# A change to a kernel

A Trainium2 kernel in raw Bass. Each change is traced through the code before it is run; then its result is given, and at the end why.

## The inputs

From the reference program:

~~~python
D_MODEL = 1024
BATCH = 1
SEQ = 1024
DEPTH = 1
DEC_BATCH = 8
DEC_SEQ = 8
PAST_LEN = 2048
PAGE_SIZE = 128
HEAD_DIM = 64
H_DIFF = 4
H_SB = 8
DIFF_W = H_DIFF * 2 * HEAD_DIM
SB_W = H_SB * HEAD_DIM
MIX_W = DIFF_W + SB_W
N_BUCKETS = 32
MAX_DISTANCE = 128
N_GROUPS = 4
EXPERTS_PER_GROUP = 4
TOP_K_INNER = 2
D_EXPERT = 256
Q_BLOCK = 128
NORM_EPS = 1e-6
SUBLN_EPS = 1e-5
kernel_name = 'hymba_diffattn_stickbreak_hmoe_step'
_drawn_inputs = setup_inputs
def setup_inputs(seed: int = 0) -> dict:
    key = jax.random.key(seed)
    ks = jax.random.split(key, 24)
    n_pages = PAST_LEN // PAGE_SIZE
    n_pool = (DEC_BATCH * n_pages * 5) // 4
    nrm = lambda k, s, sc: jax.random.normal(k, s, jnp.float32) * sc
    page_table = jax.random.permutation(ks[0], n_pool)[:DEC_BATCH * n_pages].reshape(DEC_BATCH, n_pages).astype(jnp.int32)
    return {
        'x_prompt': nrm(ks[1], (BATCH, SEQ, D_MODEL), 1.0),
        'x_sample': nrm(ks[2], (DEC_BATCH, DEC_SEQ, D_MODEL), 1.0),
        'cache_kv_diff': nrm(ks[3], (n_pool, PAGE_SIZE, DEPTH, 2, H_DIFF, 2 * HEAD_DIM), 1.0),
        'cache_kv_sb': nrm(ks[4], (n_pool, PAGE_SIZE, DEPTH, 2, H_SB, HEAD_DIM), 1.0),
        'page_table': page_table,
        'rel_bias': nrm(ks[5], (N_BUCKETS, H_DIFF), 0.5),
        'g_mix': 1.0 + nrm(ks[6], (DEPTH, D_MODEL), 0.02),
        'w_in': nrm(ks[7], (DEPTH, D_MODEL, 3 * MIX_W), D_MODEL ** -0.5),
        'lambda_q1': nrm(ks[8], (DEPTH, HEAD_DIM), 0.1),
        'lambda_k1': nrm(ks[9], (DEPTH, HEAD_DIM), 0.1),
        'lambda_q2': nrm(ks[10], (DEPTH, HEAD_DIM), 0.1),
        'lambda_k2': nrm(ks[11], (DEPTH, HEAD_DIM), 0.1),
        'subln_g': 1.0 + nrm(ks[12], (DEPTH, 2 * HEAD_DIM), 0.02),
        'w_out': nrm(ks[13], (DEPTH, MIX_W, D_MODEL), MIX_W ** -0.5),
        'g_ffn': 1.0 + nrm(ks[14], (DEPTH, D_MODEL), 0.02),
        'w_group': nrm(ks[15], (DEPTH, D_MODEL, N_GROUPS), D_MODEL ** -0.5),
        'b_group': nrm(ks[16], (DEPTH, N_GROUPS), 0.01),
        'w_erouter': nrm(ks[17], (DEPTH, D_MODEL, N_GROUPS, EXPERTS_PER_GROUP), D_MODEL ** -0.5),
        'b_erouter': nrm(ks[18], (DEPTH, N_GROUPS, EXPERTS_PER_GROUP), 0.01),
        'w_gate': nrm(ks[19], (DEPTH, N_GROUPS, EXPERTS_PER_GROUP, D_MODEL, D_EXPERT), D_MODEL ** -0.5),
        'w_up': nrm(ks[20], (DEPTH, N_GROUPS, EXPERTS_PER_GROUP, D_MODEL, D_EXPERT), D_MODEL ** -0.5),
        'w_down': nrm(ks[21], (DEPTH, N_GROUPS, EXPERTS_PER_GROUP, D_EXPERT, D_MODEL), D_EXPERT ** -0.5),
        'g_final': 1.0 + nrm(ks[22], (D_MODEL,), 0.02),
    }
def setup_inputs(seed=0):
    import zlib
    import numpy as np
    out = dict(_drawn_inputs(seed))
    spreads = {}
    factors = {'lambda_k1': 6.469,
     'lambda_q2': 6.595,
     'subln_g': 10.841,
     'b_group': 19.628,
     'b_erouter': 27.828,
     'g_final': 7.972,
     'g_ffn': 3.515}
    for name, (base, spread) in spreads.items():
        noise = np.random.default_rng([zlib.crc32(name.encode()), seed]).standard_normal(out[name].shape)
        drawn = base * np.exp(spread * noise) if base else spread * noise
        out[name] = __import__('jax').numpy.asarray(drawn.astype(out[name].dtype))
    for name, factor in factors.items():
        out[name] = (out[name] * factor).astype(out[name].dtype)
    return out
~~~

## The kernel

This version passes the check below. Parts that the changes do not touch are left out, as marked.

~~~python
import math
from contextlib import ExitStack
import numpy as np
import concourse.bass as bass
from concourse import mybir
from concourse.alu_op_type import AluOpType as ALU
ACT = mybir.ActivationFunctionType
AX = mybir.AxisListType
F32 = mybir.dt.float32
I32 = mybir.dt.int32
F32R = mybir.dt.float32r
D_MODEL = 1024
# ... lines 13 to 40 left out
W_AHEAD = 2
ROW_PLACES = 3
MOE_TILES = (TOP_K * (SEQ + N_SAMPLE) + N_EXPERTS * (P - 1)) // P
# ... lines 44 to 66 left out
    before, t.held = t.held, ExitStack()
    make(*args)
    before.close()
def clear_left(pool, t):
    for one in t.left:
        pool.sem_clear(one)
# ... lines 73 to 87 left out
def project(nc, t):
    with ExitStack() as ctx:
        sems = []
        def sb(name, shape, dt=F32):
            return ctx.enter_context(nc.sbuf_tensor(name, shape, dt))
        def ps(name, shape):
            return ctx.enter_context(nc.psum_tensor(name, shape, F32))
        def sem(name):
            sems.append(t.held.enter_context(nc.semaphore(name)))
            return sems[-1]
# ... lines 98 to 138 left out
        tables = Tables(nc, ctx, sems, t, [xT_ps[:, n, :] for n in range(2)], by_distance)
        def last_of(g):
            return number[of_group[g][-1]] + 1
        with nc.Block() as block:
# ... lines 143 to 352 left out
            def _(act):
                with nc.allow_non_contiguous_dma(reason="one small vector"):
# ... lines 355 to 423 left out
        t.left = sems
def table_places(nc, ctx, t):
    def keep(name, shape, dt=F32):
        return ctx.enter_context(nc.sbuf_tensor(name, shape, dt))
# ... lines 428 to 433 left out
class Tables:
    def __init__(self, nc, ctx, sems, t, banks, by_distance):
        def sb(name, shape, dt=F32):
            return ctx.enter_context(nc.sbuf_tensor(name, shape, dt))
        def sem(name):
            sems.append(t.held.enter_context(nc.semaphore(name)))
            return sems[-1]
# ... lines 441 to 449 left out
        self.halves = sb("map_of_halves", [P, 2])
# ... lines 451 to 456 left out
    def loads(self, sp):
# ... lines 458 to 465 left out
        sp.dma_start(self.halves[:, :], t.half_map).then_inc(self.lam_loaded, 16)
# ... lines 467 to 508 left out
    def rest(self, dve):
# ... lines 510 to 515 left out
        dve.scalar_tensor_tensor(t.row_factor[:, :], self.halves[:, 1:2], t.neg_lambda[:, 0:1], self.halves[:, 0:1],
# ... lines 517 to 675 left out
    name, it, s = use
# ... lines 677 to 687 left out
def attention(nc, t, kind):
    with ExitStack() as ctx:
        sems = []
        def sb(name, shape, dt=F32):
            return ctx.enter_context(nc.sbuf_tensor(f"{name}_{kind}", shape, dt))
        def ps(name, shape):
            return ctx.enter_context(nc.psum_tensor(f"{name}_{kind}", shape, F32))
        def sem(name):
            sems.append(t.held.enter_context(nc.semaphore(f"{name}_{kind}")))
            return sems[-1]
# ... lines 698 to 1292 left out
        if kind == STICK:
            sems += t.page_loaded + t.qk_loaded + t.v_loaded + t.oT_stored + [t.near_stick_loaded]
            sems += t.rows_stored + t.qkT_stored
        t.left = sems
# ... lines 1297 to 1308 left out
def mix_out(nc, t):
    with ExitStack() as ctx:
        sems = []
        def sb(name, shape, dt=F32):
            return ctx.enter_context(nc.sbuf_tensor(name, shape, dt))
        def ps(name, shape):
            return ctx.enter_context(nc.psum_tensor(name, shape, F32))
        def sem(name):
            sems.append(t.held.enter_context(nc.semaphore(name)))
            return sems[-1]
# ... lines 1319 to 1346 left out
        x1_stored, h_stored = t.x1_stored, t.h_stored
# ... lines 1348 to 1370 left out
        with nc.Block() as block:
            @block.sync
            def _(sp):
# ... lines 1374 to 1402 left out
                for n in range(TILES):
                    load_o(n + O_PLACES)
                    sp.wait_ge(x1_done, 2 * n + 2)
                    sp.dma_start(t.x1[n * P:(n + 1) * P, :], x1[:, n % 2, :]).then_inc(x1_stored[n % 2], 16)
                    load_x(n + 2)
                    sp.wait_ge(h_done, n + 1)
                    sp.dma_start(t.h2[n * P:(n + 1) * P, :], h[:, n % 2, :]).then_inc(h_stored[n % 2], 16)
# ... lines 1410 to 1484 left out
            def _(dve):
# ... lines 1486 to 1492 left out
                def residual(n, c):
                    m = 2 * n + c
                    cols = slice(c * BANK, (c + 1) * BANK)
                    if c == 0:
                        dve.wait_ge(x_loaded[n % 2], 16 * (n // 2 + 1))
                        if n >= 2:
                            dve.wait_ge(x1_stored[n % 2], 16 * (n // 2))
# ... lines 1500 to 1510 left out
                def h_rows(n):
# ... lines 1512 to 1515 left out
                    if n >= 2:
                        dve.wait_ge(h_stored[n % 2], 16 * (n // 2))
# ... lines 1518 to 1644 left out
        t.left = sems + t.w_out_loaded + t.oT_loaded
def route_constants(nc, ctx, t):
    def keep(name, shape, dt=F32):
        return ctx.enter_context(nc.sbuf_tensor(name, shape, dt, side="right"))
    t.rank = keep("first_wins", [P, TILES, N_GROUPS])
    t.spare = keep("spare_slots", [P, TILES])
    t.before = keep("before_less_one", [P, P])
# ... lines 1652 to 1655 left out
    t.x1_stored = [ctx.enter_context(nc.semaphore(f"x1_stored{u}")) for u in range(2)]
    t.h_stored = [ctx.enter_context(nc.semaphore(f"h2_stored{u}")) for u in range(2)]
# ... lines 1658 to 1664 left out
def expert_places(nc, ctx, t):
    def keep(name, shape, dt=F32):
        return ctx.enter_context(nc.sbuf_tensor(name, shape, dt))
# ... lines 1668 to 1680 left out
    t.x1_loaded = [ctx.enter_context(nc.semaphore(f"x1_loaded{n}")) for n in range(TILES)]
    t.g_final_loaded = ctx.enter_context(nc.semaphore("g_final_loaded"))
    t.w_ahead = [ctx.enter_context(nc.semaphore(f"expert_ahead{n}")) for n in range(W_AHEAD)]
    t.added = ctx.enter_context(nc.semaphore("expert_rows_added"))
    t.rows_loaded = [ctx.enter_context(nc.semaphore(f"slot_rows_loaded{n}")) for n in range(ROW_PLACES)]
def place_ahead(e):
    return (e + 1) % W_PLACES
def load_ahead(engine, t, e):
    n = place_ahead(e)
    for c, w in enumerate((t.w_gate, t.w_up)):
        engine.dma_start(t.w_gu[:, n, c, :, :], w[e].rearrange("(p k) n -> p k n", p=P)).then_inc(t.w_ahead[e], 16)
    engine.dma_start(t.w_dn[:, n, :, :], t.w_down[e].rearrange("(k p) n -> p k n", p=P)).then_inc(t.w_ahead[e], 16)
def gather_rows(pool, t, tile):
    pool.indirect_dma_start(t.slot_rows[:, tile % ROW_PLACES, :], None, t.h2[:, :],
                            bass.IndirectOffsetOnAxis(ap=t.slot_tok[:, tile:tile + 1], axis=0))\
        .then_inc(t.rows_loaded[tile % ROW_PLACES], 16)
def route(nc, t):
    with ExitStack() as ctx:
        sems = []
        def sb(name, shape, dt=F32):
            return ctx.enter_context(nc.sbuf_tensor(name, shape, dt))
        def sem(name):
            sems.append(t.held.enter_context(nc.semaphore(name)))
            return sems[-1]
        G, J, E = N_GROUPS, PER_GROUP, N_EXPERTS
# ... lines 1706 to 1712 left out
        one = sb("one_hot", [P, 2, TILES, J])
# ... lines 1714 to 1756 left out
        with nc.Block() as block:
            @block.vector
            def _(dve):
# ... lines 1760 to 1783 left out
                first_max(el[:, :, :], top[:, 0, :, :], one[:, 0, :, :])
                link(dve.scalar_tensor_tensor(el[:, :, :], one[:, 0, :, :], NEG, el[:, :, :], ALU.mult, ALU.add))
                link(dve.tensor_reduce(top[:, 1, :, :], el[:, :, :], axis=AX.X, op=ALU.max))
                first_max(el[:, :, :], top[:, 1, :, :], one[:, 1, :, :])
                link(dve.tensor_tensor(top[:, 2, :, :], top[:, 1, :, :], top[:, 0, :, :], ALU.subtract))
                t.n_wdiff = done[0]
                for k in range(TOP_K):
                    link(dve.tensor_tensor(hot[:, k, :, :, :], wide(one[:, k, :, :].unsqueeze(2), S4),
# ... lines 1792 to 1873 left out
            def _(sp):
                for u in range(2):
                    sp.wait_ge(t.x1_stored[u], 16 * len(range(u, TILES, 2)))
                    sp.wait_ge(t.h_stored[u], 16 * len(range(u, TILES, 2)))
# ... lines 1878 to 1887 left out
                for n in range(PAIRS):
                    if n % PLACE_CHUNK == 0:
                        pe.wait_ge(step, t.n_place[n // PLACE_CHUNK])
                    at = slice(COL_TILE * (n % LANES), COL_TILE * (n % LANES + 1))
                    last = pe.matmul(lane_ps[at, 0:P], tile_token[:, n, :], place[:, n, :], start=(n < LANES),
                                     stop=(n + LANES >= PAIRS))
                last.then_inc(laid, 1)
                pe.wait_ge(step, t.n_te)
                pe.transpose(te_ps[0:1, 0:P], te[:, :], t.ident[:, :]).then_inc(te_turned, 1)
                pe.wait_ge(lanes_kept, 1)
                pe.matmul(tok_ps[:, 0:COL_TILE], lanes[:, :], t.sums_of_parts[:, :], start=True, stop=True)\
                  .then_inc(placed, 1)
                pe.wait_ge(step, t.n_tile_gate)
                for n in range(PAIRS):
                    at = slice(COL_TILE * (n % LANES), COL_TILE * (n % LANES + 1))
                    last = pe.matmul(gate_lane_ps[at, 0:P], tile_gate[:, n, :], place[:, n, :], start=(n < LANES),
                                     stop=(n + LANES >= PAIRS))
                last.then_inc(gates_laid, 1)
                pe.wait_ge(gate_lanes_kept, 1)
                pe.matmul(gate_ps[:, 0:COL_TILE], gate_lanes[:, :], t.sums_of_parts[:, :], start=True, stop=True)\
                  .then_inc(gates_placed, 1)
            @block.scalar
            def _(act):
                act.wait_ge(step, t.n_gdiff)
                act.activation(g_exp[:, :, :], g_exp[:, :, :], ACT.Exp).then_inc(gexp, 1)
                act.wait_ge(step, t.n_wdiff)
                act.activation(top[:, 2, :, :], top[:, 2, :, :], ACT.Exp).then_inc(wexp, 1)
                act.wait_ge(laid, 1)
                act.activation(lanes[:, :], lane_ps[:, 0:P], ACT.Copy).then_inc(lanes_kept, 1)
                act.wait_ge(gates_laid, 1)
                act.activation(gate_lanes[:, :], gate_lane_ps[:, 0:P], ACT.Copy).then_inc(gate_lanes_kept, 1)
                act.wait_ge(gates_placed, 1)
                act.activation(t.slot_gate[:, :], gate_ps[:, 0:MOE_TILES], ACT.Copy)
            @block.gpsimd
            def _(pool):
                clear_left(pool, t)
                for u in range(2):
                    pool.wait_ge(t.h_stored[u], 16 * len(range(u, TILES, 2)))
                    pool.wait_ge(t.x1_stored[u], 16 * len(range(u, TILES, 2)))
                pool.wait_ge(step, t.n_slot_tok)
                gather_rows(pool, t, 0)
        t.left = sems + [t.route_loaded]
def load_final_inputs(engine, t):
    engine.dma_start(t.g_final_row, t.g_final.partition_broadcast(P)).then_inc(t.g_final_loaded, 16)
    for n in range(TILES):
        engine.dma_start(t.x1_rows[:, n, :], t.x1[n * P:(n + 1) * P, :]).then_inc(t.x1_loaded[n], 16)
def experts(nc, t):
    with ExitStack() as ctx:
        sems = []
        def sb(name, shape, dt=F32):
            return ctx.enter_context(nc.sbuf_tensor(name, shape, dt))
        def ps(name, shape):
            return ctx.enter_context(nc.psum_tensor(name, shape, F32))
        def sem(name):
            sems.append(t.held.enter_context(nc.semaphore(name)))
            return sems[-1]
        class TileCount:
            def __init__(self, name, per):
                self.sem, self.per = sem(name), per
            def reached(self, engine, tile, k=0):
                if tile >= 0:
                    engine.wait_ge(self.sem, tile * self.per + k + 1)
        w_gu, w_dn, rows, rows_loaded = t.w_gu, t.w_dn, t.slot_rows, t.rows_loaded
        gu_split = t.gu_split
        xT = sb("slot_rows_T", [P, 2, 2, KC, P], F32R)
        gate = sb("silu_gate", [P, 2, D_EXPERT])
        act_rows = sb("expert_act", [P, 2, D_EXPERT])
        aT = sb("expert_act_T", [P, 2, FK, P])
        y = sb("expert_out", [P, 2, D_MODEL])
        gu_ps = ps("gate_up_ps", [P, 2, GU])
        xT_ps = ps("slot_rows_T_ps", [P, 2, BANK])
        aT_ps = ps("act_T_ps", [P, BANK])
        y_ps = ps("expert_out_ps", [P, 2, BANK])
        gu_loaded = [sem(f"w_gate_up_loaded{n}") for n in range(W_PLACES)]
        dn_loaded = [sem(f"w_down_loaded{n}") for n in range(W_PLACES)]
        xT_done, xT_hi, xT_kept = TileCount("xT_in_psum", 2), TileCount("xT_hi_kept", 2), TileCount("xT_kept", 2)
        gu_hi, gu_lo = TileCount("w_gate_up_hi", 2), TileCount("w_gate_up_lo", 2)
        gu_done, silu = TileCount("gate_up_in_psum", 1), TileCount("silu_done", 1)
        a_done, aT_done = TileCount("act_done", 1), TileCount("aT_in_psum", 1)
        aT_kept = TileCount("aT_kept", 1)
# ... lines 1968 to 1973 stand in the diff
        out_stored = sem("out_stored")
# ... lines 1975 to 1980 stand in the diff
            return engine.value_load(t.tile_place[0:1, tile:tile + 1], min_val=0, max_val=W_PLACES - 1)
        PRODUCTS = ((0, 0), (1, 0), (0, 1))
        with nc.Block() as block:
            @block.sync
            def _(sp):
                for tile in range(MOE_TILES):
                    e = sp.value_load(t.tile_expert[0:1, tile:tile + 1], min_val=0, max_val=N_EXPERTS - 1)
                    load = sp.value_load(t.tile_load[0:1, tile:tile + 1], min_val=0, max_val=1)
                    at = place(sp, tile)
                    if tile < W_AHEAD:
                        sp.wait_ge(t.w_ahead[tile], 48)
                    gu_lo.reached(sp, tile - W_PLACES, 1)
                    if tile == W_PLACES:
                        gu_done.reached(sp, 0)
                    own_wait(sp, t)
                    for n, w in enumerate((t.w_gate, t.w_up)):
                        sp.dma_start(w_gu[:, bass.ds(at, 1), n, :, :].rearrange("p a k n -> p (a k) n"),
                                     w[bass.ds(e, 1), :, :].rearrange("e (p k) n -> p (e k) n", p=P),
                                     cond=load).then_inc(gu_loaded[tile % W_PLACES], 16)
                    y_done.reached(sp, tile - W_PLACES, 1)
                    own_wait(sp, t)
                    sp.dma_start(w_dn[:, bass.ds(at, 1), :, :].rearrange("p a k n -> p (a k) n"),
                                 t.w_down[bass.ds(e, 1), :, :].rearrange("e (k p) n -> p (e k) n", p=P),
                                 cond=load).then_inc(dn_loaded[tile % W_PLACES], 16)
                wanted = sp.value_load(t.adds_wanted[0:1, 0:1], min_val=16 * N_EXPERTS, max_val=16 * MOE_TILES)
                sp.wait_ge(t.added, wanted)
                load_final_inputs(sp, t)
                for n in range(TILES):
                    sp.wait_ge(normed, n + 1)
                    sp.dma_start(t.y[n * P:n * P + live(n), :], x[0:live(n), n, :]).then_inc(out_stored, 16)
                sp.wait_ge(out_stored, 16 * TILES)
            @block.gpsimd
            def _(pool):
                for tile in range(1, ROW_PLACES):
                    gather_rows(pool, t, tile)
                pool.memset(eps[:, 0:1], NORM_EPS).then_inc(eps_ready, 1)
                clear_left(pool, t)
                def add_rows(tile):
                    for c in range(2):
                        y_kept[c].reached(pool, tile)
                    if tile:
                        pool.wait_ge(t.added, 16 * tile)
                    pool.indirect_dma_start(t.x1[:, :], bass.IndirectOffsetOnAxis(ap=t.slot_out[:, tile:tile + 1], axis=0),
                                            y[:, tile % 2, :], None, compute_op=ALU.add).then_inc(t.added, 16)
                behind = ROW_PLACES + 2
                for tile in range(ROW_PLACES, MOE_TILES + behind):
                    if tile < MOE_TILES:
                        xT_done.reached(pool, tile - ROW_PLACES, 1)
                        gather_rows(pool, t, tile)
# ... lines 2030 to 2035 stand in the diff
                    pe.wait_ge(rows_loaded[tile % ROW_PLACES], 16 * (tile // ROW_PLACES) + 16)
                    for half in range(2):
                        xT_kept.reached(pe, tile - 1, half)
                        for k in range(4):
                            last = pe.transpose(xT_ps[:, half, k * P:(k + 1) * P],
                                                rows[:, tile % ROW_PLACES, (4 * half + k) * P:(4 * half + k + 1) * P],
                                                t.ident[:, :])
                        last.then_inc(xT_done.sem, 1)
                def gate_up(tile):
                    u = tile % 2
                    if tile == 0:
                        pe.wait_ge(t.w_ahead[0], 48)
                        for k in range(KC):
                            if k % 4 == 0:
                                xT_hi.reached(pe, 0, k // 4)
                            last = pe.matmul(gu_ps[:, 0, :].rearrange("p (c n) -> p c n", c=2), whole_T[:, k, :],
                                             w_gu[:, place_ahead(0), :, k, :], start=(k == 0), stop=(k == KC - 1))
                        last.then_inc(gu_done.sem, 1)
                        return
                    xT_kept.reached(pe, tile, 1)
                    a_done.reached(pe, tile - 2)
                    for k in range(KC):
                        if k % 4 == 0:
                            gu_lo.reached(pe, tile, k // 4)
                        for m, (a, b) in enumerate(PRODUCTS):
                            last = pe.matmul(gu_ps[:, u, :], xT[:, u, a, k, :], gu_split[:, u, b, k, :],
                                             start=(k == 0 and m == 0), stop=(k == KC - 1 and m == 2))
                    last.then_inc(gu_done.sem, 1)
                def turn_act(tile):
                    u = tile % 2
                    a_done.reached(pe, tile)
                    aT_kept.reached(pe, tile - 1)
# ... lines 2068 to 2080 stand in the diff
                            last = pe.matmul(y_ps[:, c, :], aT[:, u, k, :],
                                             w_dn[:, bass.ds(at, 1), k, c * BANK:(c + 1) * BANK]
# ... lines 2083 to 2095 stand in the diff
                def split_gu(tile):
                    raw = w_gu[:, bass.ds(place(dve, tile), 1), :, :, :].rearrange("p a c k n -> p k (a c) n")
                    for half in range(2):
                        at, u = slice(4 * half, 4 * half + 4), tile % 2
                        gu_hi.reached(dve, tile, half)
                        own_wait(dve, t)
                        dve.tensor_tensor(gu_split[:, u, 1, at, :].rearrange("p k (c n) -> p k c n", c=2), raw[:, at, :, :],
                                          gu_split[:, u, 0, at, :].bitcast(F32).rearrange("p k (c n) -> p k c n", c=2),
                                          ALU.subtract).then_inc(gu_lo.sem, 1)
                def split_rows(tile):
                    for half in range(2):
                        at, u = slice(4 * half, 4 * half + 4), tile % 2
                        xT_hi.reached(dve, tile, half)
                        dve.tensor_tensor(xT[:, u, 1, at, :], xT_ps[:, half, :].rearrange("p (k c) -> p k c", c=P),
                                          xT[:, u, 0, at, :].bitcast(F32), ALU.subtract).then_inc(xT_kept.sem, 1)
                def multiply(tile):
                    u = tile % 2
                    silu.reached(dve, tile)
                    aT_done.reached(dve, tile - 2)
                    dve.tensor_tensor(act_rows[:, u, :], gu_ps[:, u, D_EXPERT:GU], gate[:, u, :], ALU.mult)\
                       .then_inc(a_done.sem, 1)
                def keep_y(tile):
                    u = tile % 2
                    y_done.reached(dve, tile, 1)
                    if tile >= 2:
                        dve.wait_ge(t.added, 16 * (tile - 1))
                    dve.tensor_scalar_mul(y[:, u, BANK:D_MODEL], y_ps[:, 1, :], t.slot_gate[:, tile:tile + 1])\
                       .then_inc(y_kept[1].sem, 1)
                dve.sem_inc(gu_lo.sem, gu_lo.per)
                dve.sem_inc(xT_kept.sem, xT_kept.per)
                for tile in range(MOE_TILES):
                    if tile + 1 < MOE_TILES:
                        split_gu(tile + 1)
                    multiply(tile)
                    if tile + 1 < MOE_TILES:
                        split_rows(tile + 1)
                    if tile:
                        keep_y(tile - 1)
                keep_y(MOE_TILES - 1)
                dve.wait_ge(t.g_final_loaded, 16)
                for m, (n0, n1) in enumerate(NORMS):
                    dve.wait_ge(roots, m + 2)
                    dve.reciprocal(ss[:, 2, n0:n1], ss[:, 1, n0:n1]).then_inc(rstd, 1)
                    dve.wait_ge(rstd, m + 1)
                    for n in range(n0, n1):
                        dve.scalar_tensor_tensor(x[:, n, :], x[:, n, :], ss[:, 2, n:n + 1], g_row, ALU.mult, ALU.mult)\
                           .then_inc(normed, 1)
            @block.scalar
            def _(act):
                def split_gu(tile):
                    raw = w_gu[:, bass.ds(place(act, tile), 1), :, :, :].rearrange("p a c k n -> p k (a c) n")
                    act.wait_ge(gu_loaded[tile % W_PLACES], 32 * (tile // W_PLACES) + 32)
                    if tile < W_AHEAD:
                        act.wait_ge(t.w_ahead[tile], 48)
                    gu_done.reached(act, tile - 2)
                    own_wait(act, t)
                    for half in range(2):
                        at, u = slice(4 * half, 4 * half + 4), tile % 2
                        act.activation(gu_split[:, u, 0, at, :].rearrange("p k (c n) -> p k c n", c=2), raw[:, at, :, :],
                                       ACT.Copy).then_inc(gu_hi.sem, 1)
                def split_rows(tile):
                    u = tile % 2
                    for half in range(2):
                        xT_done.reached(act, tile, half)
                        gu_done.reached(act, tile - 2)
                        at = slice(4 * half, 4 * half + 4)
                        act.activation(xT[:, u, 0, at, :] if tile else whole_T[:, at, :],
                                       xT_ps[:, half, :].rearrange("p (k c) -> p k c", c=P), ACT.Copy)\
                           .then_inc(xT_hi.sem, 1)
                def swish(tile):
                    u = tile % 2
                    gu_done.reached(act, tile)
                    a_done.reached(act, tile - 2)
                    act.activation(gate[:, u, :], gu_ps[:, u, 0:D_EXPERT], ACT.Silu).then_inc(silu.sem, 1)
                def keep_act(tile):
                    u = tile % 2
                    aT_done.reached(act, tile)
                    y_done.reached(act, tile - 2, 1)
                    act.activation(aT[:, u, :, :], aT_ps[:, 0:FK * P].rearrange("p (k c) -> p k c", c=P), ACT.Copy)\
                       .then_inc(aT_kept.sem, 1)
                def keep_y(tile):
                    u = tile % 2
                    y_done.reached(act, tile, 0)
                    if tile >= 2:
                        act.wait_ge(t.added, 16 * (tile - 1))
                    act.activation(y[:, u, 0:BANK], y_ps[:, 0, :], ACT.Copy, scale=t.slot_gate[:, tile:tile + 1])\
                       .then_inc(y_kept[0].sem, 1)
                act.sem_inc(gu_hi.sem, gu_hi.per)
                split_rows(0)
                for tile in range(MOE_TILES):
                    if tile + 1 < MOE_TILES:
                        split_gu(tile + 1)
                    swish(tile)
                    if tile + 1 == MOE_TILES:
                        act.wait_ge(eps_ready, 1)
                        act.activation(eps[:, 1:2], eps[:, 0:1], ACT.Sqrt).then_inc(roots, 1)
                    if tile + 1 < MOE_TILES:
                        split_rows(tile + 1)
                    keep_act(tile)
                    if tile:
                        keep_y(tile - 1)
                keep_y(MOE_TILES - 1)
                for m, (n0, n1) in enumerate(NORMS):
                    for n in range(n0, n1):
                        act.wait_ge(t.x1_loaded[n], 16)
                        if n:
                            act.wait_ge(squares, n)
                        act.activation(t.square3, x[:, n, :], ACT.Square, accum_out=ss[:, 0, n:n + 1]).then_inc(squares, 1)
                    act.wait_ge(squares, n1)
                    act.activation(ss[:, 1, n0:n1], ss[:, 0, n0:n1], ACT.Sqrt, scale=1.0 / D_MODEL, bias=eps[:, 0:1])\
                       .then_inc(roots, 1)
# ... lines 2207 to 2213 stand in the diff
    ratio = np.maximum(n, 1).astype(np.float32) / np.float32(exact)
    large = exact + (np.log(ratio) / np.float32(math.log(MAX_DISTANCE / exact)) * np.float32(N_BUCKETS - exact))\
        .astype(np.int32)
    return np.where(n < exact, n, np.minimum(large, N_BUCKETS - 1))
def host_constants():
    n = 2 * P - 1 - np.arange(DIST)
    table = np.zeros((N_BUCKETS + 2, DIST), np.float32)
    seen = n >= 0
    table[buckets_of(np.maximum(n, 0))[seen], np.arange(DIST)[seen]] += 1
    table[N_BUCKETS - 1, seen] -= 1
    table[N_BUCKETS, n < 0] = NEG
    table[N_BUCKETS + 1, n <= 0] = NEG
    mask_rows = np.zeros((2, H_DIFF + 1), np.float32)
    mask_rows[0, :H_DIFF] = 1
    mask_rows[1, H_DIFF] = 1
    half = np.arange(P) // DEC_SEQ % 2
    half_map = np.stack([1 - half, half], 1).astype(np.float32)
    rank = np.tile(np.arange(N_GROUPS, 0, -1, dtype=np.float32), (TILES, 1))
    spare = np.zeros((P, TILES), np.float32)
    spare[N_SAMPLE:, PT] = N_SLOTS + np.arange(N_SAMPLE, P)
    before = np.triu(np.ones((P, P), np.float32), 1) - 1
    token = (np.arange(TILES)[None] * P + np.arange(P)[:, None] + 1).astype(np.float32)
    more = {"rank_const": rank, "spare_const": spare,
            "before_const": before, "token_const": token,
            "sum_map": np.tile(np.eye(COL_TILE, dtype=np.float32), (P // COL_TILE, 1)),
            "column_const": np.arange(P, dtype=np.float32)}
    return more | {"bucket_table": table, "mask_rows": mask_rows, "half_map": half_map, "eye": np.eye(P, dtype=np.float32)}
INPUTS = ["x", "cache_d", "cache_s", "page_table", "rel_bias", "g_mix", "w_in", "lambda_q1", "lambda_k1", "lambda_q2",
          "lambda_k2", "subln_g", "w_out", "g_ffn", "w_group", "b_group", "w_erouter", "b_erouter", "w_gate", "w_up",
          "w_down", "g_final", "eye", "bucket_table", "mask_rows", "half_map", "rank_const", "column_const", "spare_const", "before_const", "token_const", "sum_map"]
OUTPUTS = ["y", "new_kvd", "new_kvs"]
def step_kernel(nc, t):
    def scratch(name, shape, dt=F32):
        return nc.dram_tensor(name, shape, dt).ap()
    t.n_pool = t.cache_d.shape[0]
    t.qT = scratch("scratch_qT", (P, BLOCKS, ALL))
    t.kT = scratch("scratch_kT", (P, BLOCKS, ALL))
    t.oT = scratch("scratch_oT", (P, BLOCKS, ALL))
    t.bias_dram = scratch("scratch_bias", (H_DIFF + 1, P, DIST))
    t.near_dram = scratch("scratch_near", (H_DIFF, P, NEAR))
    t.x1 = scratch("scratch_x1", (ALL + P, D_MODEL))
    t.h2 = scratch("scratch_h2", (ALL, D_MODEL))
    t.held, t.left = ExitStack(), []
    with ExitStack() as ctx:
        constants(nc, ctx, t)
        t.logits = ctx.enter_context(nc.sbuf_tensor("logits", [P, TILES, N_LOGITS], F32))
        with ExitStack() as att:
            table_places(nc, att, t)
            with ExitStack() as ahead:
                page_places(nc, ahead, t, "pages_ahead")
            t.page_loaded = [att.enter_context(nc.semaphore(f"page_loaded{n}")) for n in range(PAGE_PLACES)]
            t.rows_stored = [att.enter_context(nc.semaphore(f"rows_stored{u}")) for u in range(3)]
            t.qkT_stored = [att.enter_context(nc.semaphore(f"qkT_stored{u}")) for u in range(3)]
            stage(t, project, nc, t)
            page_places(nc, att, t, "pages")
            t.sample_o = att.enter_context(nc.sbuf_tensor("sample_o", [P, DEC_BATCH, P], F32))
            t.head_oT = att.enter_context(nc.sbuf_tensor("head_oT", [P, 2, SEQ], F32))
            t.oT_tiles = att.enter_context(nc.sbuf_tensor("oT_tiles", [P, O_PLACES, FAR_BLOCKS, P], F32))
            t.oT_loaded = [ctx.enter_context(nc.semaphore(f"oT_loaded{u}")) for u in range(O_PLACES)]
            t.w_out_raw = t.page_rows[:, 0:BLOCKS, :, :, :].rearrange("p k e b n -> p k (e b n)")
            t.w_out_loaded = [att.enter_context(nc.semaphore(f"w_out_loaded{k}")) for k in range(BLOCKS)]
            with ExitStack() as heads:
                head_places(nc, heads, t)
                stage(t, attention, nc, t, DIFF)
                stage(t, attention, nc, t, STICK)
            route_constants(nc, ctx, t)
            stage(t, mix_out, nc, t)
        expert_places(nc, ctx, t)
        with ExitStack() as parts:
            t.gu_split = parts.enter_context(nc.sbuf_tensor("w_gate_up_split", [P, 2, 2, KC, GU], F32R))
            stage(t, route, nc, t)
            stage(t, experts, nc, t)
        t.held.close()
def kernel(**inputs):
    import concourse.bacc as bacc
    from types import SimpleNamespace
    from concourse.bass_utils import run_bass_kernel_spmd
    a = {k: np.asarray(v) for k, v in inputs.items()}
    n_pool = a["cache_kv_diff"].shape[0]
    host = host_constants()
# ... lines 2294 to 2324 left out
~~~

## The check

Each version is built for the chip and then run in the instruction-level simulator with its race detector on. The run must end, and the outputs must be finite and agree with the reference within bounds. A version can fail by a data race, a semaphore race, a deadlock, NaN or inf, wrong values, a read of memory that it has not written, or a refusal by the build. The simulator fills memory that was never written with NaN and refuses most reads of bytes that still belong to an earlier tile.

## Change 1, to the kernel above

~~~diff
--- before.py
+++ after.py
@@ -1968,6 +1968,7 @@
         y_done = TileCount("y_in_psum", 2)
         y_kept = [TileCount("y_half0_kept", 1), TileCount("y_half1_kept", 1)]
         whole_T = y[:, 1, :].rearrange("p (k c) -> p k c", c=P)
+        used_after_norm = len(sems)
         x, g_row = t.x1_rows, t.g_final_row
         ss = sb("sum_squares3", [P, 3, TILES])
         eps = sb("norm_eps", [P, 2])
@@ -1975,6 +1976,8 @@
         squares, eps_ready, roots = sem("squares3_done"), sem("norm_eps_ready"), sem("roots3_done")
         rstd, normed = sem("rstd3_done"), sem("out_done")
         NORMS = ((0, 1), (1, 3), (3, 5), (5, 7), (7, TILES))
+        passed_by_all = sems[0:used_after_norm] + t.w_ahead + t.rows_loaded + t.x1_stored + t.h_stored + \
+            [t.g_final_loaded, t.added]
         def live(n):
             return P if n < PT else N_SAMPLE
         def place(engine, tile):
@@ -2030,6 +2033,9 @@
                     if tile >= behind:
                         add_rows(tile - behind)
                 pool.wait_ge(t.added, 16 * MOE_TILES)
+                pool.wait_ge(normed, 1)
+                for one in passed_by_all:
+                    pool.sem_clear(one)
             @block.tensor
             def _(pe):
                 def turn_rows(tile):
@@ -2068,13 +2074,13 @@
                     for k in range(FK):
                         last = pe.transpose(aT_ps[:, k * P:(k + 1) * P], act_rows[:, u, k * P:(k + 1) * P], t.ident[:, :])
                     last.then_inc(aT_done.sem, 1)
-                def down(tile):
+                def down(tile, halves=(0, 1)):
                     u, at = tile % 2, place(pe, tile)
                     aT_kept.reached(pe, tile)
                     pe.wait_ge(dn_loaded[tile % W_PLACES], 16 * (tile // W_PLACES) + 16)
                     if tile < W_AHEAD:
                         pe.wait_ge(t.w_ahead[tile], 48)
-                    for c in range(2):
+                    for c in halves:
                         y_kept[c].reached(pe, tile - 1)
                         own_wait(pe, t)
                         for k in range(FK):
@@ -2083,13 +2089,16 @@
                                              .rearrange("p a n -> p (a n)"), start=(k == 0), stop=(k == FK - 1))
                         last.then_inc(y_done.sem, 1)
                 turn_rows(0)
-                for tile in range(MOE_TILES):
+                for tile in range(MOE_TILES - 1):
                     gate_up(tile)
-                    if tile + 1 < MOE_TILES:
-                        turn_rows(tile + 1)
+                    turn_rows(tile + 1)
                     if tile:
                         down(tile - 1)
                     turn_act(tile)
+                gate_up(MOE_TILES - 1)
+                down(MOE_TILES - 2, (0,))
+                turn_act(MOE_TILES - 1)
+                down(MOE_TILES - 2, (1,))
                 down(MOE_TILES - 1)
             @block.vector
             def _(dve):
@@ -2207,7 +2216,7 @@
         with nc.Block() as block:
             @block.gpsimd
             def _(pool):
-                for one in sems + t.w_ahead + t.rows_loaded + t.x1_stored + t.h_stored + t.x1_loaded + [t.g_final_loaded, t.added]:
+                for one in [one for one in sems if one not in passed_by_all] + t.x1_loaded:
                     pool.sem_clear(one)
 def buckets_of(n):
     exact = N_BUCKETS // 2
~~~

### Trace

1. The hunks in order.
- Hunk 1: `used_after_norm = len(sems)`, an index into `sems` taken after `y_kept` is made.
- Hunk 2: `passed_by_all`, holding `sems[0:used_after_norm]` (`gu_loaded`, `dn_loaded`, all TileCount semaphores up to `y_kept`), `t.w_ahead`, `t.rows_loaded`, `t.x1_stored`, `t.h_stored`, `t.g_final_loaded`, `t.added`.
- Hunk 3: GpSimd gains `pool.wait_ge(normed, 1)` and clears `passed_by_all` inside the main block.
- Hunk 4: `down` takes `halves`; touches `y_ps`, `y_kept`, `y_done`, `aT_kept`, `dn_loaded`.
- Hunk 5: the last PE trip is peeled and `down(MOE_TILES - 2)` is split round `turn_act(MOE_TILES - 1)`; touches `aT_ps`, `a_done`, `aT_done`.
- Hunk 6: the closing block clears only the remaining `sems` and `t.x1_loaded`.

2. Constants. `MOE_TILES = (TOP_K * (SEQ + N_SAMPLE) + N_EXPERTS * (P - 1)) // P` is (2·1088 + 16·127) // 128 = 4208 // 128 = 32, taking N_SAMPLE as 8·8 and N_EXPERTS as 4·4. The peeled tiles are 30 and 31.

3. Hunks 1 and 2. Is a semaphore still in use after the norm caught in the slice? `out_stored`, `squares`, `eps_ready`, `roots`, `rstd` and `normed` are made after the index is taken, so they stay out. `t.x1_loaded` is not in the list either. `used_after_norm` is bound before its use. The slice holds what step 1 listed and nothing more.

4. Hunk 5, PE order. Old tail: `gate_up(31)`, `down(30)` halves 0 and 1, `turn_act(31)`, `down(31)`. New tail: `gate_up(31)`, `down(30, (0,))`, `turn_act(31)`, `down(30, (1,))`, `down(31)`. Trips 0 to 30 are as before: trip 0 runs `gate_up(0)`, `turn_rows(1)`, `turn_act(0)`; trip 15 runs `turn_rows(16)`, `down(14)`; trip 30 runs `turn_rows(31)`, `down(29)`, `turn_act(30)`. Every tile is still turned once.

5. `y_done` counts, per 2. `down(29)` leaves 60. `down(30, (0,))` gives 61, which ScalarE's `y_done.reached(act, 30, 0)` wants (30·2+0+1). `down(30, (1,))` gives 62, wanted by `y_done.reached(dve, 30, 1)`. `down(31)` gives 63 and 64. Each value still names the same half.

6. Does the earlier `turn_act(31)` close a cycle? It waits `a_done` ≥ 32 and `aT_kept` ≥ 31.
- `a_done` 32 comes from `multiply(31)`. Before it VectorE runs `keep_y(29)` (`y_done` ≥ 60, `added` ≥ 16·28) and `multiply(31)` itself needs `silu` ≥ 32 and `aT_done` ≥ 30.
- `swish(31)` needs `gu_done` ≥ 32 and `a_done` ≥ 30; before it stand `keep_act(30)` and `keep_y(29)`, needing `y_done` ≥ 58 and 59.
- `added` ≥ 448 needs `add_rows(27)`, which needs `y_kept` of tile 27 only.
None needs `y_done` 62. Then `down(30, (1,))` waits `y_kept[1]` ≥ 30, given by VectorE's `keep_y(29)`, already past. ScalarE's `keep_act(31)` needs `aT_done` ≥ 32 and `y_done` ≥ 60, both supplied before `down(30, (1,))`. No cycle forms.

7. Data in the split. `turn_act(31)` writes `aT_ps` after `aT_kept.reached(pe, tile - 1)`, so tile 30's copy out is complete. `keep_act(31)` now may run while `down(30, (1,))` streams: it writes `aT[:, 1]` while PE reads `aT[:, 0]`, disjoint slots. It reads `aT_ps` while PE writes `y_ps[:, 1, :]`; the two lie in separate tensors and take a bank each, and the four PSUM tensors total 2+2+1+2 = 7 banks if GU and BANK are 512. Each half opens its group with `start=(k == 0)` in its own bank, and the transposes between the halves clear bits only in the bank of `aT_ps`, as the Trainium skill's page "PSUM — Partial Sum Buffer" bounds a zero region to one bank. `place(pe, 30)` is loaded twice from unchanged `t.tile_place`; one more value load. The halves stay independent.

8. Hunk 3, what `normed` ≥ 1 implies. The first `normed` increment follows `dve.wait_ge(roots, 2)`. `roots` 2 comes from the Sqrt after `act.wait_ge(squares, 1)`, after `act.wait_ge(t.x1_loaded[0], 16)`, whose DMA SP issues in `load_final_inputs`, after `sp.wait_ge(t.added, wanted)`. Are all waits on the cleared semaphores behind that point?
- VectorE: `gu_hi`, `xT_hi`, `silu`, `aT_done`, `y_done`, `added` and `dve.wait_ge(t.g_final_loaded, 16)` all stand before the norm loop.
- ScalarE: its tile-loop waits and `keep_y(31)` stand before the Square whose `squares` increment feeds the chain.
- SP: `w_ahead`, `gu_lo`, `gu_done`, `y_done` and `added` waits stand before the issue of the `x1_loaded[0]` DMA. After it SP waits only on `normed` and `out_stored`.
- PE: its last waits are in `down(31)`, before the matmul giving `y_done` 64, which VectorE's `keep_y(31)` waits on.
- GpSimd: its own waits precede the clears; `pool.wait_ge(t.added, 16 * MOE_TILES)` is directly before.
A dangerous one is SP's wait on `t.added`, which GpSimd's own wait does not cover; `pool.wait_ge(normed, 1)` covers it.

9. Are all increments landed before the clears?
- `added` has reached 512, its final value.
- `gu_loaded`: tile 31's two DMAs are waited by ScalarE's `split_gu(31)`; tile 0's count is included in the later waits on place 0. `dn_loaded`: waited in `down` for each tile.
- `rows_loaded`: tiles 29, 30, 31 are waited in `turn_rows`. `w_ahead` reaches 48 at SP.
- `xT_done` 64 is waited by ScalarE, `xT_hi` 64 and `gu_hi` 64 by VectorE, `xT_kept` 64 and `gu_lo` 64 by `gate_up(31)`, `gu_done` 32 by `swish`, `silu` 32 by `multiply`, `a_done` 32 by PE, `aT_done` 32 by `keep_act`, `aT_kept` 32 by `down(31)`, both `y_kept` 32 by `add_rows(31)`.
- `g_final_loaded` 16 is waited by VectorE. `x1_stored` and `h_stored` were met in full by GpSimd in `route`.
Every final value has a waiter upstream of the clear.

10. `own_wait(engine, t)` is defined in lines left out. Its printed calls all lie in the tile loops, ahead of the chain of step 8.

11. The new GpSimd wait. Nothing GpSimd does after it feeds `normed`, and `eps_ready` was raised at its start. `normed` climbs by 1 from one engine and is not cleared here, so SP's `sp.wait_ge(normed, n + 1)` is untouched.

12. Hunk 6. The two lists together equal the old list. `one not in passed_by_all` compares handles; members match by identity, and the definition of equality on handles is not printed. The closing block clears `out_stored`, `squares`, `eps_ready`, `roots`, `rstd`, `normed` and `t.x1_loaded` at their old place.

13. Weighing. The PE reorder keeps all counts, forms no cycle and touches disjoint slots and banks. The riskiest new access is the clear of `t.added` while SP, VectorE and ScalarE still run; `pool.wait_ge(normed, 1)` closes it through `roots`, `squares` and `t.x1_loaded[0]`. The remaining risk is a semaphore race at these clears, possible only through unprinted lines. The version is expected to pass.

Verdict before the run: it passes the check (chance of passing: 80 in 100).

### Result

The version failed with a semaphore race.

~~~text
SemaphoreRace: Pool (I-25081) drains, which waits for semaphore $133  to reach 160, the software DGE's count for the DMAs it queued on it, but the semaphore is at 0 after being decremented or cleared by Pool (I-19820) without a dma_reset: on hardware Pool is still waiting (dma_reset the semaphore before clearing it).
~~~

## Trying a fix

The message says that Pool's drain I-25081 wants $133 at 160, the count of software DGE transfers queued on it, while Pool's clear I-19820 had left 0. Among the cleared semaphores, `rows_loaded` and `added` are raised in the printed code by Pool's DMAs. Tiles 2, 5, ..., 29 use `rows_loaded[2]`: 10 gathers of 16 make 160, so $133 is likely that one. `added` ends at 512. The drain is likely the end of the main block, which `for one in passed_by_all:` now precedes; the old clears stood in the next block. Landed data and passed waits are not enough: the drain must still see the count. Both kinds of semaphore therefore go back to the closing block, while the other early clears stay.

~~~diff
--- before.py
+++ after.py
@@ -1977,6 +1977,5 @@
         rstd, normed = sem("rstd3_done"), sem("out_done")
         NORMS = ((0, 1), (1, 3), (3, 5), (5, 7), (7, TILES))
-        passed_by_all = sems[0:used_after_norm] + t.w_ahead + t.rows_loaded + t.x1_stored + t.h_stored + \
-            [t.g_final_loaded, t.added]
+        passed_by_all = sems[0:used_after_norm] + t.w_ahead + t.x1_stored + t.h_stored + [t.g_final_loaded]
         def live(n):
             return P if n < PT else N_SAMPLE
@@ -2217,5 +2216,5 @@
             @block.gpsimd
             def _(pool):
-                for one in [one for one in sems if one not in passed_by_all] + t.x1_loaded:
+                for one in [one for one in sems if one not in passed_by_all] + t.x1_loaded + t.rows_loaded + [t.added]:
                     pool.sem_clear(one)
 def buckets_of(n):
~~~

Pool's drain should find `rows_loaded` and `added` at their full counts, and the closing block clears them where the passing version did. Every semaphore is still cleared once. The remaining early clears are guarded by `normed`; in the printed code no Pool DMA raises them. The issuer of `t.w_ahead` is not printed: if it is Pool, its DMAs were likely drained in an earlier block. A second fault hidden behind the first is the main risk, and it looks small. Chance of passing: 87 in 100.

The patched version passed the check.

The message names one semaphore, and the run confirms that the refusal came from the early clears of `rows_loaded` and `added`, of one kind or both; the patched version was not run on a chip. It confirms neither that $133 is `rows_loaded[2]` nor which block's end holds the drain, both guesses at what is not printed. The patch cures the fault. It gives up only the early clear of four semaphores; the others and the PE reorder stay. No run tested either kind alone.

## Why change 1 failed

The rule comes from the message: a Pool drain waits for each software-DGE semaphore to reach the count of the DMAs queued on it, so a clear without a `dma_reset` must not come first. Before the change the closing block protected these lines, its clears likely coming after the main block's drain. The message says that on hardware Pool would still be waiting, a hang; no run on a chip tested this.

The trace in hindsight. Step 8 went wrong at "GpSimd: its own waits precede the clears". It counted only written `wait_ge` calls and assumed that nothing on Pool consults these semaphores afterwards. Step 9's check that `rows_loaded` and `added` reach their final values is true but does not cover the drain. Step 12 noted "The two lists together equal the old list" without asking what the move across a block boundary gave up.

Step 13 named `t.added` as riskiest for another reason, the waits of other engines, and its "possible only through unprinted lines" is false: the printed `pool.indirect_dma_start` calls and the moved clears show the risk. Step 6's "needs `y_kept` of tile 27 only" omits `pool.wait_ge(t.added, 16 * tile)`, without effect. The counts in steps 4 to 7 hold, and the patched version, which keeps the PE reorder, passed.

To carry over. Wherever a `sem_clear` is placed or moved, check which engine issues the DMAs counted on the semaphore. If GpSimd issues them, Pool's next drain still waits for their full count, even after every written wait has passed. As the message puts it, a `dma_reset` of the semaphore comes before the clear; or, as in this kernel's closing block, where no Pool DMA follows, the clear comes after that drain.
